# Last sixteen chunks of the up projection: TensorE product and ScalarE Gelu worked in two column halves

A Trainium2 kernel in raw Bass, reviewed for correctness before it was run.

## The reference

~~~python
import jax, jax.numpy as jnp
from jax import lax
import numpy as np
D_MODEL = 1024
BATCH = 1
SEQ = 512
DEPTH = 2
CHUNK = 64
D_MIX = D_MODEL
D_CONV = D_MIX // 2
D_POOL = D_MIX - D_CONV
CONV_HEADS = 8
CONV_WIDTH = 31
POOL_WINDOWS = (2, 4, 8, 16)
N_POOL_GROUPS = len(POOL_WINDOWS)
POOL_GROUP = D_POOL // N_POOL_GROUPS
D_IN = 2 * D_CONV + D_POOL
PEER_HEADS = 8
N_KEYS = 128
N_EXPERTS = N_KEYS * N_KEYS
D_KEY = 256
D_HALF = D_KEY // 2
PEER_TOPK = 16
PEER_BLOCK = 128
EPS = 1e-6
kernel_name = "hybrid_conv_pool_peer_encoder"
def rmsnorm(x, g):
    xf = x.astype(jnp.float32)
    y = xf * lax.rsqrt(jnp.mean(xf * xf, axis=-1, keepdims=True) + EPS)
    return (y * g.astype(jnp.float32)).astype(x.dtype)
def modulate(h, shift, scale):
    return h * (1 + scale[:, None, :]) + shift[:, None, :]
def conv_mixer(z_val, z_gate, w_dw, b_dw, ln_g, ln_b):
    u = z_val * jax.nn.sigmoid(z_gate)
    y = lax.conv_general_dilated(
        u, w_dw[:, None, :], window_strides=(1,),
        padding=[(CONV_WIDTH - 1, 0)],
        dimension_numbers=("NWC", "WIO", "NWC"),
        feature_group_count=D_CONV) + b_dw
    yf = y.astype(jnp.float32)
    mu = jnp.mean(yf, axis=-1, keepdims=True)
    var = jnp.mean(jnp.square(yf - mu), axis=-1, keepdims=True)
    yn = (yf - mu) * lax.rsqrt(var + EPS) * ln_g.astype(jnp.float32) + ln_b.astype(jnp.float32)
    return jax.nn.silu(yn).astype(z_val.dtype)
def pool_mixer(z, w_grp, b_grp, scale):
    B, S, _ = z.shape
    zf = z.astype(jnp.float32)
    cs = jnp.cumsum(zf, axis=1)
    t1 = jnp.arange(1, S + 1, dtype=jnp.float32)[None, :, None]
    outs = []
    for g, w in enumerate(POOL_WINDOWS):
        sl = slice(g * POOL_GROUP, (g + 1) * POOL_GROUP)
        csg = cs[:, :, sl]
        lagged = jnp.pad(csg, ((0, 0), (w, 0), (0, 0)))[:, :S]
        cnt = jnp.minimum(t1, float(w))
        outs.append((csg - lagged) / cnt - zf[:, :, sl])
    p = jnp.concatenate(outs, axis=-1).astype(z.dtype).reshape(B, S, N_POOL_GROUPS, POOL_GROUP)
    y = jnp.einsum("bsgc,gcd->bsgd", p, w_grp) + b_grp
    return y.reshape(B, S, D_POOL) * scale
def peer(h, w_q, sub_keys, u_tab, v_tab):
    B, S, D = h.shape
    T = B * S
    hf = h.reshape(T, D)
    q = (hf @ w_q).reshape(T, PEER_HEADS, 2, D_HALF)
    s = jnp.einsum("thpd,hpkd->thpk", q, sub_keys).astype(jnp.float32)
    top_v, top_i = lax.top_k(s, PEER_TOPK)
    comb = (top_v[:, :, 0, :, None] + top_v[:, :, 1, None, :]).reshape(
        T, PEER_HEADS, PEER_TOPK * PEER_TOPK)
    best_v, best_j = lax.top_k(comb, PEER_TOPK)
    i1 = jnp.take_along_axis(top_i[:, :, 0], best_j // PEER_TOPK, axis=-1)
    i2 = jnp.take_along_axis(top_i[:, :, 1], best_j % PEER_TOPK, axis=-1)
    idx = (i1 * N_KEYS + i2).astype(jnp.int32)
    gate = jax.nn.softmax(best_v, axis=-1).astype(h.dtype)
    M = PEER_HEADS * PEER_TOPK
    nb = T // PEER_BLOCK
    xs = hf.reshape(nb, PEER_BLOCK, D)
    ids = idx.reshape(nb, PEER_BLOCK, M)
    gs = gate.reshape(nb, PEER_BLOCK, M)
    def block(args):
        xb, ib, gb = args
        a = jnp.einsum("tmd,td->tm", u_tab[ib], xb)
        wgt = gb * jax.nn.gelu(a, approximate=False)
        return jnp.einsum("tm,tmd->td", wgt, v_tab[ib])
    y = lax.map(block, (xs, ids, gs))
    return y.reshape(B, S, D)
def setup_inputs(seed: int = 0) -> dict:
    key = jax.random.key(seed)
    ks = jax.random.split(key, 24)
    f32 = jnp.float32
    D = D_MODEL
    def nrm(k, shape, scale):
        return jax.random.normal(k, shape, f32) * scale
    return {
        "x": nrm(ks[0], (BATCH, SEQ, D), 1.0),
        "c": nrm(ks[1], (BATCH, D), 1.0),
        "w_ada": nrm(ks[2], (DEPTH, D, 6 * D), 0.5 * D ** -0.5),
        "b_ada": nrm(ks[3], (DEPTH, 6 * D), 0.02),
        "norm1_g": 1.0 + nrm(ks[4], (DEPTH, D), 0.05),
        "norm2_g": 1.0 + nrm(ks[5], (DEPTH, D), 0.05),
        "w_in": nrm(ks[6], (DEPTH, D, D_IN), D ** -0.5),
        "w_out": nrm(ks[7], (DEPTH, D_MIX, D), D_MIX ** -0.5),
        "conv_w": nrm(ks[8], (DEPTH, CONV_WIDTH, D_CONV), CONV_WIDTH ** -0.5),
        "conv_b": nrm(ks[9], (DEPTH, D_CONV), 0.02),
        "conv_ln_g": 1.0 + nrm(ks[10], (DEPTH, D_CONV), 0.05),
        "conv_ln_b": nrm(ks[11], (DEPTH, D_CONV), 0.02),
        "pool_w": nrm(ks[12], (DEPTH, N_POOL_GROUPS, POOL_GROUP, POOL_GROUP), POOL_GROUP ** -0.5),
        "pool_b": nrm(ks[13], (DEPTH, N_POOL_GROUPS, POOL_GROUP), 0.02),
        "pool_scale": 1.0 + nrm(ks[14], (DEPTH, D_POOL), 0.1),
        "peer_wq": nrm(ks[15], (DEPTH, D, PEER_HEADS * D_KEY), D ** -0.5),
        "peer_keys": nrm(ks[16], (DEPTH, PEER_HEADS, 2, N_KEYS, D_HALF), D_HALF ** -0.5),
        "peer_u": nrm(ks[17], (DEPTH, N_EXPERTS, D), D ** -0.5),
        "peer_v": nrm(ks[18], (DEPTH, N_EXPERTS, D), (PEER_HEADS * PEER_TOPK) ** -0.5),
        "final_g": 1.0 + nrm(ks[19], (D,), 0.05),
    }
def reference(x, c, w_ada, b_ada, norm1_g, norm2_g, w_in, w_out, conv_w, conv_b,
              conv_ln_g, conv_ln_b, pool_w, pool_b, pool_scale, peer_wq, peer_keys,
              peer_u, peer_v, final_g):
    cond = jax.nn.silu(c)
    for l in range(DEPTH):
        mod = cond @ w_ada[l] + b_ada[l]
        sh1, sc1, g1, sh2, sc2, g2 = jnp.split(mod, 6, axis=-1)
        h = modulate(rmsnorm(x, norm1_g[l]), sh1, sc1)
        z = h @ w_in[l]
        ya = conv_mixer(z[..., :D_CONV], z[..., D_CONV:2 * D_CONV],
                        conv_w[l], conv_b[l], conv_ln_g[l], conv_ln_b[l])
        yb = pool_mixer(z[..., 2 * D_CONV:], pool_w[l], pool_b[l], pool_scale[l])
        mix = jnp.concatenate([ya, yb], axis=-1) @ w_out[l]
        x = x + g1[:, None, :] * mix
        h = modulate(rmsnorm(x, norm2_g[l]), sh2, sc2)
        x = x + g2[:, None, :] * peer(h, peer_wq[l], peer_keys[l], peer_u[l], peer_v[l])
    return rmsnorm(x, final_g)
_drawn_inputs = setup_inputs
def setup_inputs(seed=0):
    import zlib
    import numpy as np
    out = dict(_drawn_inputs(seed))
    spreads = {}
    factors = {'norm1_g': 3.355,
     'norm2_g': 8.0,
     'conv_b': 8.0,
     'conv_ln_g': 5.498,
     'conv_ln_b': 8.0,
     'pool_b': 8.0,
     'peer_wq': 2.858,
     'peer_keys': 2.828,
     'peer_u': 3.158,
     'peer_v': 2.842}
    for name, (base, spread) in spreads.items():
        noise = np.random.default_rng([zlib.crc32(name.encode()), seed]).standard_normal(out[name].shape)
        drawn = base * np.exp(spread * noise) if base else spread * noise
        out[name] = __import__('jax').numpy.asarray(drawn.astype(out[name].dtype))
    for name, factor in factors.items():
        out[name] = (out[name] * factor).astype(out[name].dtype)
    return out
~~~

## The kernel before

This version passed the check below.

Parts that the change does not touch are left out, as marked.

~~~python
from contextlib import ExitStack
import concourse.bass as bass
from concourse import mybir
ALU = mybir.AluOpType
ACT = mybir.ActivationFunctionType
AX_X = mybir.AxisListType.X
F32 = mybir.dt.float32
F32R = mybir.dt.float32r
F16 = mybir.dt.float16
U32 = mybir.dt.uint32
I32 = mybir.dt.int32
P = 128
LOWEST = -3.4028234e38
GATE_UP = 16384.0
COL_NORM1, COL_NORM2, COL_BADA = 0, 8, 16
COL_CONVB, COL_LNG, COL_LNB, COL_POOLB, COL_POOLS, COL_CONVW = 64, 68, 72, 76, 80, 84
def hybrid_encoder(nc, x_in, c_in, ada_t, win_t, wout_t, wq_t, u_t, v_t, keys_in, poolw_in, small_in,
                   finalg_in, ident_in, out):
    DEPTH, N_ADA = ada_t.shape[0], ada_t.shape[1]
    D = ada_t.shape[3]
    KC = D // P
    LAST = DEPTH - 1
    T = x_in.shape[2]
    N_WIN, N_WOUT, N_WQ, N_U, N_V = (w.shape[1] for w in (win_t, wout_t, wq_t, u_t, v_t))
    CONV = N_WIN // 3
    TAPS = 31
    WINDOWS = (2, 4, 8, 16)
    HEADS, TOPK = N_WQ // 2, 16
    SEGS = 2 * HEADS
    TT = T // P
    EPS = 1e-6
    RING = 4
    SHARED = 4
    PE_TAPS = TAPS + SHARED
    OWN_LOW = N_WIN + 2
    SUM_LAG = 3
    ADDED = 5
    TAPS_PER_LOW = 6
    GATED_AT = {18: 1, 34: 2, 50: 3}
    BEGUN = 2
    EARLY_LATER = 4
    LATER_SLOTS = 4
    UPAD, ZPAD = TAPS - 1, max(WINDOWS)
# ... lines 44 to 48 left out
    CHUNKS = base
    ROUNDS = CHUNKS // RING
    NEXT_SLOTS = 8
    NEXT_FROM = 3
    NEXT_ROUNDS = (N_ADA - NEXT_SLOTS) // RING
    ADA_FIRST = 2 * KC
    LATER = N_ADA - ADA_FIRST
    ADA_EARLY = 2
    RETRIEVING = 14 * N_U // 32
    EXTRA = 16
    TG = T - P
    TD = TG - EXTRA
    PICKS = HEADS * TOPK
    GROUPS = P // EXTRA
    EXTRA_TURNS = PICKS // GROUPS
    TURNS = EXTRA_TURNS + PICKS
    ROWS = 4
    EARLY_ROWS = 12
    FETCHED = TURNS - EARLY_ROWS
    TOK = 8
    GTOK = 64
    GBLOCKS = TG // GTOK
    EARLY, LATE = RETRIEVING + 2 * RING, TG // TOK
    G_OF = [(GBLOCKS + 1) // 2, GBLOCKS // 2]
    EARLY_FROM = 12
    FULL_FROM = EARLY_FROM + EARLY_ROWS
    CELLS_AHEAD = 5
    assert ROWS == RING and EARLY_ROWS <= N_U - EARLY - LATE
    assert RING * (FULL_FROM - 1) + 5 * (N_V // RING - FULL_FROM) == FETCHED
    GCH = GTOK // TOK
    PER_BANK = 512 // P
    ga_dram = nc.dram_tensor("ga_scratch", [N_U, P, T], F32, kind="Internal").ap()
    g_dram = nc.dram_tensor("g_scratch", [GBLOCKS, P, N_U, GTOK], F32, kind="Internal").ap()
    ctx = ExitStack()
    with ctx:
        def sb(name, shape, dt=F32):
            return ctx.enter_context(nc.sbuf_tensor(name, shape, dt))
        def sem(name):
            return ctx.enter_context(nc.semaphore(name))
# ... lines 88 to 138 left out
        v_rows = v_t.rearrange("l e p d -> (l e p) d")
        ga_cells = ga_dram.rearrange("e p t -> (e p t)").unsqueeze(1)
        u_flat, z_flat = (t[:, :, :].rearrange("p c t -> p (c t)") for t in (u_pad, z_pad))
        own_rows = [u_flat[:, 0:D], u_flat[:, D:2 * D], z_flat[:, 0:D], part(24, 2)]
# ... lines 143 to 168 left out
            return part((0 if n < EARLY_LATER else 16) + 2 * s, 2)
        hb = hf.bitcast(F16)
        hot2 = hb[:, 0:2 * TOK * P].rearrange("p (b j i) -> p b j i", b=2, j=TOK)
        hot1 = hb[:, 2 * TOK * P:6 * TOK * P].rearrange("p (b j q i) -> p b j q i", b=2, j=TOK, q=2)
        bank = ctx.enter_context(nc.psum_tensor("bank", [P, 8, 512], F32))
        tile_landed = [sem(f"tile_landed{s}") for s in range(RING)]
        tile_used = [sem(f"tile_used{s}") for s in range(RING)]
        x_landed, const_landed, cond_landed = sem("x_landed"), sem("const_landed"), sem("cond_landed")
        small_landed, poolw_landed, keys_landed = sem("small_landed"), sem("poolw_landed"), sem("keys_landed")
        consts_made, cond_ready = sem("consts_made"), sem("cond_ready")
        x_new = sem("x_new")
        squared, summed, var_ready, root_ready = sem("squared"), sem("summed"), sem("var_ready"), sem("root_ready")
        roots_made, spread, down_done = sem("roots_made"), sem("spread"), sem("down_done")
        scaled, h_ready = sem("scaled"), sem("h_ready")
        dve_step, act_step, pool_step = sem("dve_step"), sem("act_step"), sem("pool_step")
        coef_ready = sem("coef_ready")
        ada_landed = [sem(f"ada_landed{s}") for s in range(RING)]
        ada_used = [sem(f"ada_used{s}") for s in range(RING)]
        next_landed = [sem(f"next_landed{s}") for s in range(NEXT_SLOTS)]
        next_used = [sem(f"next_used{s}") for s in range(NEXT_SLOTS)]
        later_landed = [sem(f"later_landed{s}") for s in range(LATER_SLOTS)]
        later_used = [sem(f"later_used{s}") for s in range(LATER_SLOTS)]
        sig_ready, u_ready, z_ready = sem("sig_ready"), sem("u_ready"), sem("z_ready")
        pads_zeroed, pooled_ready, pool_product = sem("pads_zeroed"), sem("pooled_ready"), sem("pool_product")
        conv_ready, centered, ln_squared, normed = sem("conv_ready"), sem("centered"), sem("ln_squared"), sem("normed")
        ln_summed = sem("ln_summed")
        taps_made, conv_last, conv_part, last_ready = sem("taps_made"), sem("conv_last"), sem("conv_part"), sem("last_ready")
        mix_a_ready = sem("mix_a_ready")
        hi_ready_h, lo_ready_h = sem("hi_ready_h"), sem("lo_ready_h")
        q_ready, score_product, score_ready = sem("q_ready"), sem("score_product"), sem("score_ready")
        split_hi, chunk_done, gelu_done = sem("split_hi"), sem("chunk_done"), sem("gelu_done")
        ga_stored = [sem(f"ga_stored{s}") for s in range(RING)]
        retrieved, exp_done, gate_ready = sem("retrieved"), sem("exp_done"), sem("gate_ready")
        turned = sem("turned")
        hot_ready, gate_product, gate_copied = sem("hot_ready"), sem("gate_product"), sem("gate_copied")
        g_stored = [sem(f"g_stored{b}") for b in range(2)]
        ga_landed = [sem(f"ga_landed{s}") for s in range(RING)]
        g_landed = [sem(f"g_landed{s}") for s in range(2)]
        w_step, v_high, w_ready = sem("w_step"), sem("v_high"), sem("w_ready")
        own_ready, own_spread, early_landed = sem("own_ready"), sem("own_spread"), sem("early_landed")
        early_cells = [sem(f"early_cells{n}") for n in range(EARLY_ROWS // ROWS)]
        early_weighed, early_used = sem("early_weighed"), sem("early_used")
        cells_landed = [sem(f"cells_landed{n}") for n in range(ROWS)]
        rows_landed = [sem(f"rows_landed{n}") for n in range(ROWS)]
        rows_used, own_done = sem("rows_used"), sem("own_done")
        own_weighed = sem("own_weighed")
        square_added = sem("square_added")
        taps_begun, pool_bias_ready = sem("taps_begun"), sem("pool_bias_ready")
        out_ready, out_stored = sem("out_ready"), sem("out_stored")
        ROOTS = 3
        def wait_landed(eng, l, first, n):
            eng.wait_ge(tile_landed[n % RING], 16 * ROUNDS * l + 16 * first + 16 * (n // RING) + 16)
        def wait_hi(eng, l, first, n):
            eng.wait_ge(split_hi, CHUNKS * l + RING * first + (n + 1))
        def wait_lo(eng, l, first, n):
            eng.wait_ge(tile_used[n % RING], ROUNDS * l + first + (n // RING) + 2)
        def wait_product(eng, l, first, n):
            eng.wait_ge(chunk_done, CHUNKS * l + RING * first + (n + 3))
        def settle(eng):
            eng.nop(nofuse=True)
        block = ctx.enter_context(nc.Block())
        @block.sync
        def _(sp):
            sp.dma_start(x[:, :, :], x_in).then_inc(x_landed, 16)
            sp.dma_start(cond[:, :], c_in.to_broadcast([P, D])).then_inc(cond_landed, 16)
            sp.dma_start(finalg[:, :], finalg_in).then_inc(const_landed, 16)
            sp.dma_start(ident[:, :], ident_in).then_inc(const_landed, 16)
# ... lines 236 to 245 left out
            with sp.Fori(0, DEPTH) as l:
# ... lines 247 to 300 left out
                def load_back(first, n):
                    c, slot = RING * first + n, n % RING
                    sp.wait_ge(w_ready, N_V * l + RING * first + (n + 1))
                    if n % 2:
                        pair = n // 2 % 2
                        sp.dma_start(g_in[:, pair, :, :], g_dram[:, :, bass.ds(RING * first + (n - 1), 2), :]
                                     .rearrange("b p c t -> p b (c t)")).then_inc(g_landed[pair], 16)
                    sp.dma_start(ga_in[:, slot, :], ga_dram[c][:, 0:TG]).then_inc(ga_landed[slot], 16)
                load_tile(l, v_t, 0, 0, stages["v"])
                for b in range(2):
                    sp.wait_ge(g_stored[b], 16 * G_OF[b] * l + 16 * G_OF[b] + 16)
                for s in range(RING):
                    sp.wait_ge(ga_stored[s], 16 * (N_U // RING) * l + 16 * (N_U // RING - 2) + 16)
                for n in range(RING):
                    load_back(0, n)
                for s in range(1, RING):
                    load_tile(l, v_t, s, 0, stages["v"] + s)
                for s in range(RING):
                    sp.wait_ge(ga_stored[s], 16 * (N_U // RING) * l + 16 * (N_U // RING) + 16)
                settle(sp)
                with sp.Fori(0, N_V // RING - 1) as r:
# ... lines 322 to 329 left out
        def _(pe):
            for s in range(RING):
                pe.nop().then_inc(tile_used[s], 1)
            pe.nop().then_inc(chunk_done, 2)
            pe.nop().then_inc(gate_product, 2)
            pe.wait_ge(const_landed, 32)
# ... lines 336 to 338 left out
            def sum_square(n_norm, k):
                pe.wait_ge(squared, KC * n_norm + (k + 1))
                mm = sums(sq, k, k, KC - 1)
                if k == KC - 1:
                    mm.then_inc(summed, 1)
            def spread_roots(n_root):
                pe.wait_ge(roots_made, n_root + 1)
                for a in range(TT):
                    root_a = norm_tmp[:, 1, 2 * TT + a:2 * TT + a + 1]
                    mm = pe.matmul(bank[:, 1, a * P:(a + 1) * P], root_a.to_broadcast([P, P]), ident[:, :],
                                   start=True, stop=True)
                mm.then_inc(spread, 1)
            def first_two(l, stage, order, h_base):
                for n in range(2):
# ... lines 353 to 362 left out
                for n in range(2):
                    for i, k in enumerate(order):
                        if n == 0:
                            pe.wait_ge(lo_ready_h, 3 * KC * l + h_base + (i + 1))
                        mm = pe.matmul(bank[:, 2 + n, :], w_hi[:, n, k * P:(k + 1) * P], h_lo[:, k, :],
                                       start=False, stop=(i == KC - 1))
                    mm.then_inc(chunk_done, 1)
            IN_ORDER = list(range(KC))
            def pool_half(l, n):
# ... lines 372 to 379 left out
            def other_half(l):
# ... lines 381 to 391 left out
                for n in range(2):
                    for k in range(CONV):
                        if n == 0:
                            pe.wait_ge(lo_ready_h, 3 * KC * l + KC + CONV + (k + 1))
                        mm = pe.matmul(bank[:, 2 + n, :], w_hi[:, n, k * P:(k + 1) * P], h_lo[:, k, :],
                                       start=False, stop=(k == CONV - 1))
                    mm.then_inc(chunk_done, 1)
            def product(l, first, n, to):
                b = n % 2
                wait_hi(pe, l, first, n)
# ... lines 402 to 406 left out
                for k in range(KC):
                    mm = pe.matmul(to, w_lo[:, b, k * P:(k + 1) * P], h_hi[:, k, :], start=False, stop=(k == KC - 1))
                mm.then_inc(chunk_done, 1)
            for k in range(KC):
                sum_square(0, k)
            with pe.Fori(0, DEPTH) as l:
# ... lines 413 to 421 left out
                for k in range(TAPS):
                    mm = pe.matmul(bank[:, 1, :], tap(k), u_pad[:, CONV - 1, k:k + T], start=(k == 0), stop=(k == TAPS - 1))
                mm.then_inc(conv_last, 1)
                for g in range(CONV):
                    pe.wait_ge(pooled_ready, CONV * l + (g + 1))
                    pe.matmul(bank[:, 4 + g, :], poolw[:, g, :], pooled[:, g, :], start=True, stop=True)\
                      .then_inc(pool_product, 1)
                for i in range(SHARED):
                    k = TAPS - SHARED + i
                    mm = pe.matmul(bank[:, 2, :], tap(TAPS + i), u_pad[:, CONV - 2, k:k + T],
                                   start=(i == 0), stop=(i == SHARED - 1))
                mm.then_inc(conv_part, 1)
                for n, j in enumerate([0, 1, CONV - 1, CONV - 2]):
                    if j == CONV - 1:
                        pe.wait_ge(last_ready, l + 1)
                    else:
                        pe.wait_ge(conv_ready, (CONV - 1) * l + (j + 1))
                    mm = sums(conv_y, n, j, CONV - 1)
                mm.then_inc(ln_summed, 1)
                pool_half(l, 0)
                pe.wait_ge(centered, CONV * l + CONV)
                for j in range(CONV):
                    pe.wait_ge(ln_squared, CONV * l + (j + 1))
                    mm = sums(sq, j, j, CONV - 1)
                mm.then_inc(ln_summed, 1)
                pool_half(l, 1)
                spread_roots(ROOTS * l + 1)
# ... lines 449 to 454 left out
                for n, k in enumerate([0] + list(range(ADDED + 1, KC))):
                    pe.wait_ge(squared, KC * (2 * l + 1) + (k + 1))
                    mm = sums(sq, n, k, KC - ADDED - 1)
                mm.then_inc(summed, 1)
                spread_roots(ROOTS * l + 2)
                first_two(l, stages["wq"], IN_ORDER, 2 * KC)
# ... lines 461 to 466 left out
                for a in range(TT):
                    if a >= 2:
                        pe.wait_ge(score_ready, 4 * TT * l + 4 * (a - 1))
                    for s in range(SEGS):
                        mm = pe.matmul(bank[:, 4 * (a % 2) + s // 4, (s % 4) * P:(s % 4 + 1) * P],
                                       q_t[:, s, a * P:(a + 1) * P], keys_v[:, s, :], start=True, stop=True)
                        if s % 4 == 3:
                            mm.then_inc(score_product, 1)
                def up_chunk(r, s):
                    pe.wait_ge(gelu_done, N_U * l + RING * r + s + 1)
                    product(l, r, stages["u"] + s, bank[:, s % 2, :])
                pe.wait_ge(score_ready, 4 * TT * l + 4 * TT)
                settle(pe)
                with pe.Fori(0, RETRIEVING // RING + 1) as r:
                    for s in range(RING):
                        up_chunk(r, s)
                pe.wait_ge(gate_ready, l + 1)
                for n, src in enumerate((i1_f, i2_f, gate)):
                    for a in range(TT):
                        mm = pe.transpose(bank[:, 2 + n, a * P:(a + 1) * P], src[:, a, :], ident[:, :])
                mm.then_inc(turned, 1)
                for s in range(RING):
                    up_chunk(RETRIEVING // RING + 1, s)
                with pe.Fori(0, LATE // RING) as r:
                    for s in range(RING):
                        up_chunk(r + EARLY // RING, s)
                        b = s % 2
                        pe.wait_ge(hot_ready, LATE * l + RING * r + s + 1)
                        pe.wait_ge(gate_copied, LATE * l + RING * r + s + 1)
                        for j in range(TOK):
                            to = bank[:, 2 + 2 * b + j // PER_BANK, (j % PER_BANK) * P:(j % PER_BANK + 1) * P]
                            for q in range(2):
                                mm = pe.matmul(to, hot2[:, b, j, :], hot1[:, b, j, q, :], start=(q == 0), stop=(q == 1))
                        mm.then_inc(gate_product, 1)
                with pe.Fori((EARLY + LATE) // RING, N_U // RING) as r:
                    for s in range(RING):
                        up_chunk(r, s)
                def down_chunk(r, s, first=False):
                    b = s % 2
                    wait_hi(pe, l, r, stages["v"] + s)
                    pe.wait_ge(w_ready, N_V * l + RING * r + (s + 1 + RING))
                    for k in list(range(2, KC)) + [0, 1]:
                        if first and k == 0:
                            pe.wait_ge(gelu_done, N_U * l + N_U + 2)
                        for part_w in (v_hi, v_lo):
                            pe.matmul(bank[:, k, 0:TD], w_hi[:, b, k * P:(k + 1) * P], part_w[:, b, 0:TD],
                                      start=(first and part_w is v_hi), stop=False)
                    wait_lo(pe, l, r, stages["v"] + s)
                    for k in range(KC):
                        mm = pe.matmul(bank[:, k, 0:TD], w_lo[:, b, k * P:(k + 1) * P], v_hi[:, b, 0:TD],
                                       start=False, stop=False)
                    mm.then_inc(chunk_done, 1)
                pe.wait_ge(gate_copied, LATE * l + LATE + 2)
                for s in range(RING):
                    down_chunk(0, s, first=(s == 0))
                with pe.Fori(1, N_V // RING - 1) as r:
                    for s in range(RING):
                        down_chunk(r, s)
                for s in range(RING - 1):
                    down_chunk(N_V // RING - 1, s)
                r, s = N_V // RING - 1, RING - 1
                b = s % 2
                wait_hi(pe, l, r, stages["v"] + s)
                wait_lo(pe, l, r, stages["v"] + s)
                pe.wait_ge(w_ready, N_V * l + RING * r + (s + 1 + RING))
                pe.wait_ge(own_done, l + 1)
                for k in range(KC):
                    for w_part, v_part in ((w_hi, v_hi), (w_hi, v_lo), (w_lo, v_hi)):
                        pe.matmul(bank[:, k, 0:TD], w_part[:, b, k * P:(k + 1) * P], v_part[:, b, 0:TD],
                                  start=False, stop=(w_part is w_lo))
                    pe.matmul(bank[:, k, TD:TG], own_x[:, k * P:(k + 1) * P], fold[:, :], start=True, stop=True)
                    pe.matmul(bank[:, k, TG:T], own_y[:, k * P:(k + 1) * P], ident[:, :], start=True, stop=True)\
                      .then_inc(down_done, 1)
                    if k >= SUM_LAG:
                        sum_square(2 * l + 2, k - SUM_LAG)
                pe.nop(nofuse=True).then_inc(chunk_done, 1)
                for k in range(KC - SUM_LAG, KC):
                    sum_square(2 * l + 2, k)
            spread_roots(ROOTS * DEPTH)
        @block.scalar
        def _(act):
            def copy(to, of):
                return act.activation(to, of, ACT.Copy)
            act.nop().then_inc(gelu_done, 2)
            act.nop().then_inc(gate_copied, 2)
            for s in range(RING):
                act.nop().then_inc(ga_stored[s], 16)
            for b in range(2):
                act.nop().then_inc(g_stored[b], 16)
# ... lines 556 to 558 left out
            def root(n_root):
                act.preload_act_table(ACT.Sqrt)
                act.wait_ge(var_ready, n_root + 1)
                act.activation(norm_tmp[:, 1, TT:2 * TT], norm_tmp[:, 1, 0:TT], ACT.Sqrt).then_inc(root_ready, 1)
            def square(n_norm, k):
                act.wait_ge(x_new, KC * n_norm + (k + 1))
                act.activation(sq[:, k, :], x[:, k, :], ACT.Square).then_inc(squared, 1)
            with act.Fori(0, DEPTH) as l:
                def hi(first, n):
                    wait_landed(act, l, first, n)
                    wait_product(act, l, first, n - 2)
                    copy(w_hi[:, n % 2, :], ring[:, n % RING, :]).then_inc(split_hi, 1)
                act.dma_start(small[:, :], small_in[l]).then_inc(small_landed, 16)
                act.dma_start(poolw[:, :, :], poolw_in[l]).then_inc(poolw_landed, 16)
                for k in range(KC):
                    square(2 * l, k)
                root(ROOTS * l)
                hi(0, 0)
                hi(0, 1)
                def shift_hi(n_norm, col):
                    for k in range(KC):
                        act.wait_ge(scaled, KC * n_norm + (k + 1))
                        act.activation(h_hi[:, k, :], h[:, k, :], ACT.Identity, bias=mod[:, col + k:col + k + 1])\
                           .then_inc(hi_ready_h, 1)
                act.wait_ge(coef_ready, 2 * l + 1)
# ... lines 584 to 587 left out
                BEGIN_AT = {6: 1, N_WIN - 1: 2}
# ... lines 589 to 618 left out
                for g in range(CONV):
                    act.wait_ge(pool_product, CONV * l + (g + 1))
                    for to in (mix, h_hi):
                        ins = act.activation(to[:, CONV + g, :], bank[:, 4 + g, :], ACT.Identity, bias=pool_bias[:, g:g + 1],
                                             scale=small[:, COL_POOLS + g:COL_POOLS + g + 1])
                    ins.then_inc(hi_ready_h, 1)
# ... lines 625 to 628 left out
                def split_mix(j):
                    act.wait_ge(mix_a_ready, CONV * l + (j + 1))
                    copy(h_hi[:, j, :], mix[:, j, :]).then_inc(hi_ready_h, 1)
                for j in range(CONV):
                    act.wait_ge(normed, CONV * l + (j + 1))
# ... lines 634 to 638 left out
                for n in range(N_WOUT):
                    if n >= 1:
                        square(2 * l + 1, n - 1)
                    if n < N_WOUT - 1:
                        hi(0, stages["wout"] + n + 2)
                square(2 * l + 1, KC - 1)
                hi(0, stages["wout"] + N_WOUT + 1)
                root(ROOTS * l + 2)
                act.wait_ge(coef_ready, 2 * l + 2)
                shift_hi(2 * l + 1, 3 * KC)
                for n in range(N_WQ):
                    hi(0, stages["wq"] + n + 2)
                    copy(q_t[:, n, :], bank[:, 2 + n % 6, :]).then_inc(q_ready, 1)
                for s in range(LATER_SLOTS):
                    act.wait_ge(later_used[s], LATER // LATER_SLOTS + 1)
                for a in range(TT):
                    for b in range(4):
                        act.wait_ge(score_product, 4 * TT * l + (4 * a + b + 1))
                        copy(scores[:, a, 4 * b:4 * b + 4, :],
                             bank[:, 4 * (a % 2) + b, :].rearrange("p (s k) -> p s k", k=P)).then_inc(score_ready, 1)
                def gelu(r, s):
                    act.wait_ge(ga_stored[s], 16 * (N_U // RING) * l + 16 * r + 16)
                    act.activation(norm_tmp[:, s, :], bank[:, s % 2, :], ACT.Gelu).then_inc(gelu_done, 1)
                    act.wait_ge(gelu_done, N_U * l + RING * r + (s + 3))
                    act.dma_start(ga_dram[RING * r + s], norm_tmp[:, s, :]).then_inc(ga_stored[s], 16)
                act.preload_act_table(ACT.Gelu)
                with act.Fori(0, RETRIEVING // RING) as r:
                    for s in range(RING):
                        hi(r, stages["u"] + s + 2)
                        gelu(r, s)
                act.wait_ge(retrieved, TT * l + TT)
                act.activation(gate[:, :, :], gate[:, :, :], ACT.Exp).then_inc(exp_done, 1)
                act.preload_act_table(ACT.Gelu)
                for r in range(RETRIEVING // RING, EARLY // RING):
                    for s in range(RING):
                        hi(r, stages["u"] + s + 2)
                        gelu(r, s)
                act.wait_ge(own_ready, l + 1)
                for g in range(GROUPS):
                    for own, of in zip((own_i, own_e, own_g), (extra_i, extra_e, extra_g)):
                        act.dma_start(own[g * EXTRA:(g + 1) * EXTRA, 0:EXTRA_TURNS],
                                      of[P - EXTRA:P, g * EXTRA_TURNS:(g + 1) * EXTRA_TURNS]).then_inc(own_spread, 16)
                def gate_block(pair, b):
                    for n in range(GCH):
                        r = 2 * GCH // RING * pair + (EARLY + GCH * b + n) // RING
                        s = (GCH * b + n) % RING
                        hi(r, stages["u"] + s + 2)
                        gelu(r, s)
                        act.wait_ge(gate_product, LATE * l + 2 * GCH * pair + (GCH * b + n + 3))
                        if n == 0:
                            act.wait_ge(g_stored[b], 16 * G_OF[b] * l + 16 * pair + 16)
                        for half in range(TOK // PER_BANK):
                            t0 = n * TOK + half * PER_BANK
                            ins = act.activation(g_out[:, b, :, t0:t0 + PER_BANK],
                                                 bank[:, 2 + 2 * (s % 2) + half, :].rearrange("p (t i) -> p i t", i=P),
                                                 ACT.Copy, scale=1.0 / GATE_UP)
                        ins.then_inc(gate_copied, 1)
                    act.wait_ge(gate_copied, LATE * l + 2 * GCH * pair + (GCH * b + GCH + 2))
                    act.dma_start(g_dram[2 * pair + b], g_out[:, b, :, :]).then_inc(g_stored[b], 16)
                with act.Fori(0, GBLOCKS // 2) as pair:
                    for b in range(2):
                        gate_block(pair, b)
                with act.Fori((EARLY + LATE) // RING, N_U // RING - 1) as r:
                    for s in range(RING):
                        hi(r, stages["u"] + s + 2)
                        gelu(r, s)
                def split_v(r, n):
                    b = n % 2
                    act.wait_ge(w_step, N_V * l + RING * r + (n + 1))
                    wait_product(act, l, r, stages["v"] + n - 2)
                    copy(v_hi[:, b, 0:TD], ga_in[:, n % RING, 0:TD]).then_inc(v_high, 1)
                for s in range(RING):
                    if s >= 2:
                        act.wait_ge(w_step, N_V * l + (s - 1))
                        copy(v_hi[:, s - 2, 0:TD], ga_in[:, s - 2, 0:TD]).then_inc(v_high, 1)
                    hi(N_U // RING - 1, stages["u"] + s + 2)
                    gelu(N_U // RING - 1, s)
                def high_rounds(start, end):
                    with act.Fori(start, end) as r:
                        for s in range(RING):
                            split_v(r, s + 2)
                            hi(r, stages["v"] + s + 2)
                high_rounds(0, N_V // RING - 1)
                for s in range(RING - 2):
                    split_v(N_V // RING - 1, s + 2)
                    hi(N_V // RING - 1, stages["v"] + s + 2)
            for k in range(KC):
                square(2 * DEPTH, k)
            root(ROOTS * DEPTH)
        @block.gpsimd
        def _(pool):
            pool.memset(ones[:, :], 1.0).then_inc(consts_made, 1)
            pool.iota(iota_i, [[1, P]], base=0, channel_multiplier=0).then_inc(pool_step, 1)
            pool.wait_ge(pool_step, 1)
            pool.tensor_copy(iota_f[:, :], iota_i[:, 0:16]).then_inc(pool_step, 1)
            pool.tensor_copy(iota_b[:, :], iota_i).then_inc(consts_made, 1)
            pool.memset(row_base[:, :], 0.0).then_inc(consts_made, 1)
            pool.wait_ge(consts_made, 3)
            pool.iota(iota_i[:, 0:1], [[1, 1]], base=T - P, channel_multiplier=1).then_inc(pool_step, 1)
            pool.wait_ge(pool_step, 3)
            pool.tensor_copy(own_token[:, :], iota_i[:, 0:1]).then_inc(consts_made, 1)
            for l in range(DEPTH):
                pool.wait_ge(x_new, 2 * KC * l + KC)
                pool.memset(u_pad[:, :, 0:UPAD], 0.0)
                pool.memset(z_pad[:, :, 0:ZPAD], 0.0)
                pool.memset(psum_a[:, :, 0:ZPAD], 0.0).then_inc(pads_zeroed, 1)
                pool.wait_ge(pads_zeroed, l + 1)
                def lo(first, n):
                    wait_hi(pool, l, first, n)
                    pool.tensor_tensor(w_lo[:, n % 2, :], ring[:, n % RING, :], w_hi[:, n % 2, :].bitcast(F32),
                                       ALU.subtract).then_inc(tile_used[n % RING], 1)
                for n in range(OWN_LOW, N_WIN + RING):
                    lo(0, n)
                with pool.Fori(N_WIN // RING + 1, (stages["u"] + EARLY) // RING) as r:
                    for s in range(RING):
                        lo(r, s)
                pool.wait_ge(own_ready, l + 1)
                pool.wait_ge(own_spread, 16 * 3 * GROUPS * l + 16 * 3 * GROUPS)
                def fetch_rows(n, to, landed):
                    pool.indirect_dma_start(to, None, v_rows,
                                            bass.IndirectOffsetOnAxis(ap=own_i[:, n:n + 1].bitcast(U32), axis=0))\
                        .then_inc(landed, 16)
# ... lines 761 to 773 left out
                for j in range(ROWS - 1):
                    fetch_rows(EARLY_ROWS + j, own_rows[j % ROWS], rows_landed[j % ROWS])
                pool.wait_ge(gate_product, LATE * l + LATE + 2)
                for n in range(EARLY_ROWS):
                    if n == 4:
                        for b in range(2):
                            pool.wait_ge(g_stored[b], 16 * G_OF[b] * l + 16 * G_OF[b] + 16)
                    pool.wait_ge(split_hi, CHUNKS * l + (stages["u"] + EARLY + LATE + n + 1))
                    fetch_rows(n, early_rows[n], early_landed)
                j = ROWS - 1
                fetch_rows(EARLY_ROWS + j, own_rows[j % ROWS], rows_landed[j % ROWS])
                for s in range(RING):
                    pool.wait_ge(ga_stored[s], 16 * (N_U // RING) * l + 16 * (N_U // RING) + 16)
                for j in range(ROWS + 2):
                    fetch_cells(j)
# ... lines 789 to 797 left out
        def _(dve):
            steps = [0]
            POOL_STEPS = sum(w.bit_length() - 1 + 2 for w in WINDOWS)
            STEPS = 3 * 4 + 4 + (CONV - 1) * TAPS - SHARED + 1 - (CONV - 2) * BEGUN + POOL_STEPS + TT * (5 * (SEGS + HEADS) + 12) + 15
# ... lines 802 to 820 left out
            FIRST = 3
# ... lines 822 to 869 left out
            with dve.Fori(0, DEPTH) as l:
# ... lines 871 to 873 left out
                def lo_h(n_norm, n, col):
                    for k in range(KC):
                        dve.wait_ge(hi_ready_h, 3 * KC * l + (n + k + 1))
                        dve.scalar_tensor_tensor(h_lo[:, k, :], h[:, k, :], mod[:, col + k:col + k + 1],
                                                 h_hi[:, k, :].bitcast(F32), ALU.add, ALU.subtract).then_inc(lo_ready_h, 1)
                norm_roots(l, 2 * l, ROOTS * l)
                settle(dve)
# ... lines 881 to 1106 left out
                dve.nop().then_inc(own_ready, 1)
                dve.wait_ge(turned, l + 1)
                count(dve.tensor_copy(i1_t, bank[:, 2, 0:TG]))
                count(dve.tensor_copy(i2_t, bank[:, 3, 0:TG]))
# ... lines 1111 to 1115 left out
                with dve.Fori(0, LATE // RING) as r:
                    for s in range(RING):
                        b = s % 2
                        wait_hi(dve, l, r + (stages["u"] + EARLY) // RING, s)
                        dve.tensor_tensor(w_lo[:, b, :], ring[:, s, :], w_hi[:, b, :].bitcast(F32), ALU.subtract)\
                           .then_inc(tile_used[s], 1)
                        dve.wait_ge(gate_product, LATE * l + RING * r + (s + 1))
                        for j in range(TOK):
                            t = RING * TOK * r + (s * TOK + j)
# ... lines 1125 to 1130 left out
                OF_SLOT = FETCHED // ROWS
                WEIGHED = 2 + OF_SLOT
                def weigh(n):
                    for s in range(ROWS):
                        dve.wait_ge(cells_landed[s], 16 * OF_SLOT * l + 16 * n + 16)
                    cols = bass.ds(ROWS * n + EARLY_ROWS, ROWS)
                    dve.tensor_tensor(own_w[:, cols], own_w[:, cols], own_g[:, cols], ALU.mult).then_inc(own_weighed, 1)
                def add(n, s, to):
                    dve.wait_ge(rows_landed[s], 16 * OF_SLOT * l + 16 * n + 16)
                    dve.wait_ge(own_weighed, WEIGHED * l + n + 3)
# ... lines 1141 to 1163 left out
                for to in (own_x, own_y):
                    dve.memset(to, 0.0).then_inc(own_weighed, 1)
                def weights(r, s):
                    dve.wait_ge(ga_landed[s % RING], 16 * (N_V // RING) * l + 16 * r + (16 * (s // RING) + 16))
# ... lines 1168 to 1171 left out
                def low_halves(r, s):
# ... lines 1173 to 1177 left out
                    dve.tensor_tensor(w_lo[:, b, :], ring[:, s, :], w_hi[:, b, :].bitcast(F32), ALU.subtract)\
                       .then_inc(tile_used[s], 1)
                def step(r, s, own, last=False):
                    low_halves(r, s)
                    if not last:
# ... lines 1183 to 1197 left out
                def five_adds(r, s):
                    four_adds(r + 0 * l, s)
                    if s == 1:
                        add_early(r - EARLY_FROM)
                def four_rounds(q, last=False):
                    for c in range(4 * RING):
                        def some_adds(r, s):
# ... lines 1205 to 1218 left out
                FOURS = (N_V // RING - FULL_FROM) // 4
# ... lines 1220 to 1232 left out
def kernel(**inputs):
# ... lines 1234 to 1236 left out
    L = inputs["w_ada"].shape[0]
    D = inputs["w_ada"].shape[1]
    KC = D // P
# ... lines 1240 to 1269 left out
    for name, v in arrays.items():
        arrays[name] = v = np.ascontiguousarray(v)
        args[name] = nc.dram_tensor(name, v.shape, mybir.dt.from_np(v.dtype), kind="ExternalInput").ap()
    seq = a["x"].shape[1]
    out = nc.dram_tensor("out", [P, KC, seq], F32, kind="ExternalOutput").ap()
# ... lines 1275 to 1278 left out
~~~

## The change

In the tail of the up stage, after the gate blocks, each chunk's product is computed as two groups of 256 token columns instead of one group of 512. A new semaphore, `half_done`, tells ScalarE when the first 256 columns are complete, so that Gelu on them runs while TensorE computes the rest. The split of a later weight tile, `hi`, goes between the two Gelu halves, and its wait for the whole product also covers the second half. This takes half of the Gelu off the path between one chunk and the next.

~~~diff
--- before.py
+++ after.py
@@ -198,9 +198,9 @@
         q_ready, score_product, score_ready = sem("q_ready"), sem("score_product"), sem("score_ready")
         split_hi, chunk_done, gelu_done = sem("split_hi"), sem("chunk_done"), sem("gelu_done")
         ga_stored = [sem(f"ga_stored{s}") for s in range(RING)]
         retrieved, exp_done, gate_ready = sem("retrieved"), sem("exp_done"), sem("gate_ready")
-        turned = sem("turned")
+        turned, half_done = sem("turned"), sem("half_done")
         hot_ready, gate_product, gate_copied = sem("hot_ready"), sem("gate_product"), sem("gate_copied")
         g_stored = [sem(f"g_stored{b}") for b in range(2)]
         ga_landed = [sem(f"ga_landed{s}") for s in range(RING)]
         g_landed = [sem(f"g_landed{s}") for s in range(2)]
@@ -497,11 +497,30 @@
                             to = bank[:, 2 + 2 * b + j // PER_BANK, (j % PER_BANK) * P:(j % PER_BANK + 1) * P]
                             for q in range(2):
                                 mm = pe.matmul(to, hot2[:, b, j, :], hot1[:, b, j, q, :], start=(q == 0), stop=(q == 1))
                         mm.then_inc(gate_product, 1)
+                def up_halves(r, s):
+                    b = s % 2
+                    pe.wait_ge(gelu_done, N_U * l + RING * r + s + 1)
+                    wait_hi(pe, l, r, stages["u"] + s)
+                    for half in range(2):
+                        cols = slice(half * T // 2, (half + 1) * T // 2)
+                        to = bank[:, b, cols]
+                        for k in range(KC):
+                            for part_h in (h_hi, h_lo):
+                                pe.matmul(to, w_hi[:, b, k * P:(k + 1) * P], part_h[:, k, cols],
+                                          start=(k == 0 and part_h is h_hi), stop=False)
+                        if half == 0:
+                            wait_lo(pe, l, r, stages["u"] + s)
+                        for k in range(KC):
+                            mm = pe.matmul(to, w_lo[:, b, k * P:(k + 1) * P], h_hi[:, k, cols],
+                                           start=False, stop=(k == KC - 1))
+                        if half == 0:
+                            mm.then_inc(half_done, 1)
+                    mm.then_inc(chunk_done, 1)
                 with pe.Fori((EARLY + LATE) // RING, N_U // RING) as r:
                     for s in range(RING):
-                        up_chunk(r, s)
+                        up_halves(r, s)
                 def down_chunk(r, s, first=False):
                     b = s % 2
                     wait_hi(pe, l, r, stages["v"] + s)
                     pe.wait_ge(w_ready, N_V * l + RING * r + (s + 1 + RING))
@@ -697,12 +716,20 @@
                     act.dma_start(g_dram[2 * pair + b], g_out[:, b, :, :]).then_inc(g_stored[b], 16)
                 with act.Fori(0, GBLOCKS // 2) as pair:
                     for b in range(2):
                         gate_block(pair, b)
+                TAIL = N_U - EARLY - LATE
+                def gelu_halves(r, s):
+                    act.wait_ge(ga_stored[s], 16 * (N_U // RING) * l + 16 * r + 16)
+                    act.wait_ge(half_done, TAIL * l + RING * r + (s + 1 - EARLY - LATE))
+                    act.activation(norm_tmp[:, s, 0:T // 2], bank[:, s % 2, 0:T // 2], ACT.Gelu)
+                    hi(r, stages["u"] + s + 2)
+                    act.activation(norm_tmp[:, s, T // 2:T], bank[:, s % 2, T // 2:T], ACT.Gelu).then_inc(gelu_done, 1)
+                    act.wait_ge(gelu_done, N_U * l + RING * r + (s + 3))
+                    act.dma_start(ga_dram[RING * r + s], norm_tmp[:, s, :]).then_inc(ga_stored[s], 16)
                 with act.Fori((EARLY + LATE) // RING, N_U // RING - 1) as r:
                     for s in range(RING):
-                        hi(r, stages["u"] + s + 2)
-                        gelu(r, s)
+                        gelu_halves(r, s)
                 def split_v(r, n):
                     b = n % 2
                     act.wait_ge(w_step, N_V * l + RING * r + (n + 1))
                     wait_product(act, l, r, stages["v"] + n - 2)
@@ -710,10 +737,9 @@
                 for s in range(RING):
                     if s >= 2:
                         act.wait_ge(w_step, N_V * l + (s - 1))
                         copy(v_hi[:, s - 2, 0:TD], ga_in[:, s - 2, 0:TD]).then_inc(v_high, 1)
-                    hi(N_U // RING - 1, stages["u"] + s + 2)
-                    gelu(N_U // RING - 1, s)
+                    gelu_halves(N_U // RING - 1, s)
                 def high_rounds(start, end):
                     with act.Fori(start, end) as r:
                         for s in range(RING):
                             split_v(r, s + 2)
~~~

## The check

The check is the build for the chip, then a run in the instruction-level simulator with its race detector on. The run must end, and the outputs must be finite and agree with the reference within bounds. The ways it can end:

A. it passes
B. a data race: two accesses to the same memory (SBUF, PSUM or DRAM) that nothing orders, a PSUM bank conflict among them
C. a semaphore race: a wait that different increments can meet, or an increment or clear that is not ordered with a wait and can change what the wait sees
D. deadlock or hang: instructions wait on each other for ever, whether the build finds the cycle, the simulator stops, or the run times out
E. NaN or inf turns up in an output or on the way
F. wrong values: finite, but they differ from the reference by more than the check allows
G. a read of memory that was never written or still holds another tile's data, or an access out of bounds
H. the build refuses the kernel: no space, an operand or instruction that the hardware rules do not allow, or a check of the builder such as low-precision accumulation
I. the chip stops the program with an error

## The review, before the run

**Sizes.** T = 512, N_U = 128, RETRIEVING = 56, EARLY = 64, LATE = 48. TAIL is therefore 16, and the tail rounds are r = 28 to 31. ScalarE runs 28 to 30 in the `Fori` and 31 unrolled, which matches the 16 chunks of TensorE.

**Semaphore counts (safe).**
- `half_done` rises once per `up_halves`, 16 per layer. The wait `TAIL * l + RING * r + (s + 1 - EARLY - LATE)` gives 1 at l=0, r=28, s=0, gives 16 at r=31, s=3, and gives 17 at the start of layer 1. Only TensorE increments it.
- `chunk_done` still rises once per chunk, on the last matmul of half 1.
- `gelu_done` still rises once per chunk, on the second activation. For chunk n TensorE waits for n+1, which with the initial 2 means that Gelu n-2 is done in both halves.

**Deadlock (safe).** `hi` for chunk n+2 waits for product n. Product n needs `hi` n, issued two chunks earlier, together with its low half and Gelu n-2. The first Gelu half needs only `half_done`, which TensorE posts before half 1. Moving the `ga_stored` wait ahead of `hi` adds no cycle, because that store was issued one round earlier.

**Buffers in SBUF (safe).**
- `w_hi` and `w_lo` are rewritten only after `chunk_done` of chunk n, so half 1 still reads the right tiles. The single `wait_lo` in half 0 covers half 1 by program order.
- `norm_tmp[:, s, :]` is guarded by `ga_stored[s]`. Its DMA waits for `gelu_done`, posted after both halves. One increment after several activations already appears in `gate_block`.
- `b = s % 2` agrees with `product`, since `stages["u"]` must be a multiple of RING for the existing DVE code that reads `ring[:, s, :]`.

**Second Gelu half (safe).** `hi(r, stages["u"] + s + 2)` contains `wait_product(act, l, first, n - 2)`, which is this chunk's whole product.

**Accumulation flags and numerics (safe).** `start` in half 1 clears the written-bits of the whole bank, but half 0 has finished accumulating and its data stay. Each half has the three hi/lo products over 8 values of k.

**The bank itself (least trust).** Both halves go to one bank: `to = bank[:, b, cols]`. `bank` is `[P, 8, 512]` in F32, so `bank[:, b, :]` is exactly one 2 KiB bank, and columns 0:256 and 256:512 share it on all 128 partitions.

After `mm.then_inc(half_done, 1)`, TensorE goes straight into half 1 with no wait: the `wait_lo` is skipped, and nothing asks whether ScalarE has read. Half 1 is 24 matmuls of 256 columns into `bank[:, b, 256:512]`. ScalarE is meanwhile released by the same increment and runs `act.activation(norm_tmp[:, s, 0:T // 2], bank[:, s % 2, 0:T // 2], ACT.Gelu)`.

The next event that joins the two engines is `chunk_done`, which ScalarE awaits only after issuing that read. Nothing orders the read with half 1's writes. By the ScalarE page's fit the read takes about 186 + 0.833·256 ≈ 400 ns. At 2.4 GHz, 24 × 256 columns stream for at least about 2.5 µs, so the two overlap whenever ScalarE is prompt, which is the purpose of the change.

Disjoint columns do not help. The Trainium skill's PSUM page says that TensorE writing and ScalarE reading one bank and 32-partition quadrant together is a collision even at disjoint columns. It is not arbitrated, and the reader mostly gets wrong data.

In the code shown, the older stages hand over whole banks. Up products alternate between banks 0 and 1, gate products between 2–3 and 4–5, and `first and k == 0` waits for every Gelu before the down stage enters banks 0 and 1. The first exposure is at l=0, r=28, s=0, on bank 0.

A repair would put the halves into different banks. Banks 6 and 7 look idle in the shown part of this phase.

**Chances.** A 12%, B 80%, C 1%, D 2%, E 0.5%, F 2%, G 0.5%, H 1.5%, I 0.5%.

Forecast: B

## The result

The version failed with a data race.

~~~text
PsumBankConflict: PSUM bank conflict (core 0): Activation READ(bank) and the earlier PE WRITE(bank) both use PSUM bank 0, partitions 0-31, and nothing orders them: the earlier instruction is PE instruction #4514 and engine Activation is only synchronized with PE instructions through #4490. Two engines may not access one 2048-byte PSUM bank within the same 32-partition quadrant at the same time, reads included and whether or not their bytes overlap (here partitions 0-127 on PE and 0-127 on Activation): the bank is one single-ported RAM per partition and the hardware does not arbitrate. On trn2 the NEFF runs to completion and NRT reports TRAINIUM_NC_ERROR_TYPE_PSUM_COLLISION (NRT_EXEC_COMPLETED_WITH_ERR, code 1004), a colliding read can return corrupted data and a colliding Activation or DVE write is mostly dropped; measured for every pairing of a PE write, an Activation read or write and a DVE read or write in one block, clean across quadrants and across banks. Order the two with a semaphore wait, or put them on different banks. (neuron-cc's scheduler fences such pairs, in a pass concourse does not run; Tile serializes the accesses to each PSUM bank.)
Prior Instruction I-3126 :  PE Matmult out=[dt.float32@bank_set+256:[[4096, 128], [1, 256]]] in=[dt.float32r@h_hi_set+3840:[[4096, 128], [1, 256]], dt.float32r@w_lo_set+896:[[2048, 128], [1, 128]]] start_tensor_calc=False stop_tensor_calc=True tile_size=(128, 128) tile_position=(0, 0)  update:S[chunk_done]++1
Current Instruction I-5032 : ACT Activation wait:S[half_done]>=R[Activation_tmp_5029] out=[dt.float32@norm_tmp_set:[[2048, 128], [1, 256]]] in=[dt.float32@bank_set:[[4096, 128], [1, 256]], 0, 1, 0] func=ActivationFunctionType.Gelu 
~~~

## The repair

A later version passed the same check. Against the failing version:

~~~diff
--- before.py
+++ after.py
@@ -498,19 +498,19 @@
                             for q in range(2):
                                 mm = pe.matmul(to, hot2[:, b, j, :], hot1[:, b, j, q, :], start=(q == 0), stop=(q == 1))
                         mm.then_inc(gate_product, 1)
                 def up_halves(r, s):
                     b = s % 2
                     pe.wait_ge(gelu_done, N_U * l + RING * r + s + 1)
                     wait_hi(pe, l, r, stages["u"] + s)
                     for half in range(2):
                         cols = slice(half * T // 2, (half + 1) * T // 2)
-                        to = bank[:, b, cols]
+                        to = bank[:, 6 * half + b, 0:T // 2]
                         for k in range(KC):
                             for part_h in (h_hi, h_lo):
                                 pe.matmul(to, w_hi[:, b, k * P:(k + 1) * P], part_h[:, k, cols],
                                           start=(k == 0 and part_h is h_hi), stop=False)
                         if half == 0:
                             wait_lo(pe, l, r, stages["u"] + s)
                         for k in range(KC):
                             mm = pe.matmul(to, w_lo[:, b, k * P:(k + 1) * P], h_hi[:, k, cols],
                                            start=False, stop=(k == KC - 1))
@@ -519,19 +519,19 @@
                     mm.then_inc(chunk_done, 1)
                 with pe.Fori((EARLY + LATE) // RING, N_U // RING) as r:
                     for s in range(RING):
                         up_halves(r, s)
                 def down_chunk(r, s, first=False):
                     b = s % 2
                     wait_hi(pe, l, r, stages["v"] + s)
                     pe.wait_ge(w_ready, N_V * l + RING * r + (s + 1 + RING))
                     for k in list(range(2, KC)) + [0, 1]:
-                        if first and k == 0:
+                        if first and k == 6:
                             pe.wait_ge(gelu_done, N_U * l + N_U + 2)
                         for part_w in (v_hi, v_lo):
                             pe.matmul(bank[:, k, 0:TD], w_hi[:, b, k * P:(k + 1) * P], part_w[:, b, 0:TD],
                                       start=(first and part_w is v_hi), stop=False)
                     wait_lo(pe, l, r, stages["v"] + s)
                     for k in range(KC):
                         mm = pe.matmul(bank[:, k, 0:TD], w_lo[:, b, k * P:(k + 1) * P], v_hi[:, b, 0:TD],
                                        start=False, stop=False)
                     mm.then_inc(chunk_done, 1)
@@ -717,19 +717,19 @@
                 with act.Fori(0, GBLOCKS // 2) as pair:
                     for b in range(2):
                         gate_block(pair, b)
                 TAIL = N_U - EARLY - LATE
                 def gelu_halves(r, s):
                     act.wait_ge(ga_stored[s], 16 * (N_U // RING) * l + 16 * r + 16)
                     act.wait_ge(half_done, TAIL * l + RING * r + (s + 1 - EARLY - LATE))
                     act.activation(norm_tmp[:, s, 0:T // 2], bank[:, s % 2, 0:T // 2], ACT.Gelu)
                     hi(r, stages["u"] + s + 2)
-                    act.activation(norm_tmp[:, s, T // 2:T], bank[:, s % 2, T // 2:T], ACT.Gelu).then_inc(gelu_done, 1)
+                    act.activation(norm_tmp[:, s, T // 2:T], bank[:, 6 + s % 2, 0:T // 2], ACT.Gelu).then_inc(gelu_done, 1)
                     act.wait_ge(gelu_done, N_U * l + RING * r + (s + 3))
                     act.dma_start(ga_dram[RING * r + s], norm_tmp[:, s, :]).then_inc(ga_stored[s], 16)
                 with act.Fori((EARLY + LATE) // RING, N_U // RING - 1) as r:
                     for s in range(RING):
                         gelu_halves(r, s)
                 def split_v(r, n):
                     b = n % 2
                     act.wait_ge(w_step, N_V * l + RING * r + (n + 1))
                     wait_product(act, l, r, stages["v"] + n - 2)
~~~

## Which parts matter

Each of these was run through the same check:

- only the part of the repair at lines 507 to 507 (from `to = bank[:, b, cols]`) of the failing version: gave wrong values ("output 0 (1, 512, 1024): relative error 5.466e-01 (under 2e-2 is asked for); farthest at (0, 507, 987): 3.8767361640930176 for -7.292251110076904")
- only the part of the repair at lines 528 to 528 (from `if first and k == 0:`) of the failing version: failed with a data race, as before
- only the part of the repair at lines 726 to 726 (from `act.activation(norm_tmp[:, s, T // 2:T], bank[:, s % 2, T // 2:T], ACT`) of the failing version: failed with a data race, as before
- the repair without its part at lines 507 to 507 (from `to = bank[:, b, cols]`) of the failing version: failed with a data race, as before
- the repair without its part at lines 528 to 528 (from `if first and k == 0:`) of the failing version: failed with a data race ("PsumBankConflict: PSUM bank conflict (core 0): PE WRITE(bank) and the earlier Activation READ(bank) both use PSUM bank 6, partitions 0-31, and nothing orders them: the earlier instruction is Activation instruction #700 and engine PE is only synchronized with Activation instructions through #699. Two engines may not access one 2048-byte PSUM bank within the same 32-partition quadrant at the same time, reads included and whether or not their bytes overlap (here partitions 0-127 on Activation and 0-127 on PE): the bank is one single-ported RAM per partition")
- the repair without its part at lines 726 to 726 (from `act.activation(norm_tmp[:, s, T // 2:T], bank[:, s % 2, T // 2:T], ACT`) of the failing version: gave wrong values ("output 0 (1, 512, 1024): relative error 5.466e-01 (under 2e-2 is asked for); farthest at (0, 507, 987): 3.8767361640930176 for -7.292251110076904")

## Why

The fault is that two engines use one PSUM bank at the same time with nothing ordering them. In `up_halves` both halves go to `to = bank[:, b, cols]`. `bank` is `[P, 8, 512]` in F32, so columns 0:256 and 256:512 of `bank[:, b, :]` are the same 2048-byte bank on all 128 partitions.

TensorE finishes half 0, posts `mm.then_inc(half_done, 1)` and goes on to half 1, which contains no wait. ScalarE passes `act.wait_ge(half_done, ...)` and reads `bank[:, s % 2, 0:T // 2]`. The next point at which it joins TensorE is the `wait_product` inside `hi`, and that comes after the read has been issued.

The message fits this line by line.
- The PE instruction writes `bank_set+256` and updates `chunk_done`. Its inputs `h_hi_set+3840` (7·512 + 256) and `w_lo_set+896` (7·128, b = 0) give k = 7 of half 1, its last matmul.
- The Activation waits on `half_done` and reads `bank_set` from column 0. Its output starts at `norm_tmp_set`, so s = 0. The message does not print the round or layer.
- ScalarE is synchronised with PE "through #4490", and the conflicting write is #4514. The difference is 24, and half 1 has 8·2 + 8 = 24 matmuls. So #4490 fits the last matmul of half 0, the one that posts `half_done`.

The old `up_chunk` had no such overlap. It handed over a whole bank with `chunk_done` and wrote that bank again only after `gelu_done`.

The repair's three lines each have a part, and the runs separate them.

Line 507, `bank[:, 6 * half + b, 0:T // 2]`, removes the reported conflict: half 1 now writes bank 6 or 7 while ScalarE reads 0 or 1. Without it the same race returns, and the other two lines, each run alone, also leave the race. Alone, it ends the race and gives wrong values.

Line 726 moves the second Gelu to bank `6 + s % 2`. Without it, that Gelu reads columns 256:512 of banks 0 and 1, which the tail no longer writes. By the code they still hold chunks 110 and 111, the last ones that `up_chunk` computed. The farthest error, at token 507, lies in the second half. Both runs that have line 507 but lack line 726 give the identical 5.466e-01.

Line 528 guards the new banks in the down stage. `down_chunk` visits k in the order 2 to 7, then 0, 1, so a wait at `k == 0` comes after the writes to banks 6 and 7. The last `up_halves` awaited only Gelu 125. `wait_hi` for the first v tile adds ScalarE's `hi` inside `gelu_halves(31, 2)`, and the second Gelu of chunk 126, which reads bank 6, directly follows that copy. The tool's #700 against #699 fits those two neighbours. The wait at `k == 6` precedes 6, 7, 0 and 1, so it covers all four banks. The line has no effect on the original fault; the bank move makes it necessary.

This is a cure and not a silencing of the check. The overlapping accesses now use different banks, the bank reuse is awaited, and the whole repair passes with correct values.

A wait on TensorE for the first Gelu before half 1 would also order the pair, at the cost of the overlap (not run). The message does not name the trip in which the check stopped. If its numbers count executed instructions, #4514 lies in layer 0, since the up and down products of one layer alone make 112·24 + 16·48 + 128·24 = 6528 matmuls.

## On a chip

It would do harm on a chip whenever the two accesses overlap, and they are meant to. The Trainium skill's PSUM page, like the tool's message, says that a TensorE write and a ScalarE read on one bank and quadrant collide even at disjoint columns, and that the run ends with status 1004. The page says that colliding readers mostly get wrong data; the tool says that the read can return corrupted data. No chip run of this kernel is shown.

## The review in hindsight

The review was right. The step that decided it was to set the bank's size beside the slices, so that the two column halves are one bank, and then to look for a wait in half 1: "TensorE goes straight into half 1 with no wait". Counting 24 matmuls of 256 columns against a Gelu of about 400 ns showed that the overlap is to be expected. The tool's gap of 24 instructions agrees with that count.

There is one gap, in the suggested repair: "Banks 6 and 7 look idle in the shown part of this phase." That holds inside the up stage, but the next stage was not checked. The review itself had quoted `first and k == 0` as the guard for banks 0 and 1. The order `list(range(2, KC)) + [0, 1]` shows that the down stage writes banks 6 and 7 before that guard. The repair without line 528 raced on bank 6 for exactly this reason.

## What to carry to other kernels

When a product is split so that another engine can start on the first part, compute which PSUM bank each part lies in. Disjoint columns of one 2048-byte bank on the same partitions still collide, so the parts need different banks or a semaphore wait between the read and the next write.
When a part moves to another bank, move every reader with it; a reader left behind can get old data without a race report, as it did here.
Then follow the new banks to their next writer and check that its wait comes before the first write to them, in the order in which the loop visits the banks.
